# A change to a kernel

A Trainium2 kernel in raw Bass. Each change is traced through the code before it is run; then its result is given, and at the end why.

## The inputs

From the reference program:

~~~python
D_MODEL = 1024
BATCH = 1
SEQ = 1024
DEPTH = 1
CHUNK = 64
Q_BLOCK = 128
MIX_WIDTH = D_MODEL
MLA_HEADS = 4
QK_NOPE_DIM = 128
QK_ROPE_DIM = 64
V_HEAD_DIM = 128
Q_LORA_RANK = 256
KV_LORA_RANK = 128
MLA_WIDTH = MLA_HEADS * V_HEAD_DIM
POOL_WIDTH = MIX_WIDTH - MLA_WIDTH
POOL_WINDOWS = (2, 4, 8, 16)
POOL_GROUPS = len(POOL_WINDOWS)
POOL_GROUP_DIM = POOL_WIDTH // POOL_GROUPS
IN_COLS = Q_LORA_RANK + KV_LORA_RANK + QK_ROPE_DIM + POOL_WIDTH
D_FF = ((8 * D_MODEL + 3 * 256 - 1) // (3 * 256)) * 256
ROPE_THETA = 10000.0
EPS = 1e-6
SM_SCALE = (QK_NOPE_DIM + QK_ROPE_DIM) ** -0.5
N_MOD = 6
kernel_name = "hybrid_mla_pool_adaln_block"
_drawn_inputs = setup_inputs
def setup_inputs(seed: int = 0) -> dict:
    key = jax.random.key(seed)
    ks = jax.random.split(key, 24)
    f32 = jnp.float32
    nrm = lambda k, shape, s: jax.random.normal(k, shape, f32) * s
    gain = lambda k, shape: 1.0 + 0.05 * jax.random.normal(k, shape, f32)
    x = jax.random.normal(ks[0], (BATCH, SEQ, D_MODEL), f32)
    c = jax.random.normal(ks[1], (BATCH, D_MODEL), f32)
    offset = jax.random.randint(ks[2], (BATCH, 1), 0, 8192, dtype=jnp.int32)
    positions = offset + jnp.arange(SEQ, dtype=jnp.int32)[None, :]
    return {
        "x": x,
        "c": c,
        "positions": positions,
        "w_ada": nrm(ks[3], (DEPTH, D_MODEL, N_MOD * D_MODEL), 0.5 * D_MODEL ** -0.5),
        "b_ada": nrm(ks[4], (DEPTH, N_MOD * D_MODEL), 0.02),
        "g_mix": gain(ks[5], (DEPTH, D_MODEL)),
        "w_in": nrm(ks[6], (DEPTH, D_MODEL, IN_COLS), D_MODEL ** -0.5),
        "g_q": gain(ks[7], (DEPTH, Q_LORA_RANK)),
        "g_kv": gain(ks[8], (DEPTH, KV_LORA_RANK)),
        "w_uq": nrm(ks[9], (DEPTH, Q_LORA_RANK, MLA_HEADS, QK_NOPE_DIM + QK_ROPE_DIM), Q_LORA_RANK ** -0.5),
        "w_uk": nrm(ks[10], (DEPTH, KV_LORA_RANK, MLA_HEADS, QK_NOPE_DIM), KV_LORA_RANK ** -0.5),
        "w_uv": nrm(ks[11], (DEPTH, KV_LORA_RANK, MLA_HEADS, V_HEAD_DIM), KV_LORA_RANK ** -0.5),
        "w_pool": nrm(ks[12], (DEPTH, POOL_GROUPS, POOL_GROUP_DIM, POOL_GROUP_DIM), POOL_GROUP_DIM ** -0.5),
        "pool_scale": gain(ks[13], (DEPTH, POOL_WIDTH)),
        "w_o": nrm(ks[14], (DEPTH, MIX_WIDTH, D_MODEL), MIX_WIDTH ** -0.5),
        "g_ffn": gain(ks[15], (DEPTH, D_MODEL)),
        "w_gate": nrm(ks[16], (DEPTH, D_MODEL, D_FF), D_MODEL ** -0.5),
        "w_up": nrm(ks[17], (DEPTH, D_MODEL, D_FF), D_MODEL ** -0.5),
        "w_down": nrm(ks[18], (DEPTH, D_FF, D_MODEL), D_FF ** -0.5),
        "g_final": gain(ks[19], (D_MODEL,)),
    }
def setup_inputs(seed=0):
    import zlib
    import numpy as np
    out = dict(_drawn_inputs(seed))
    spreads = {}
    factors = {'g_mix': 5.294,
     'g_q': 8.0,
     'g_kv': 8.0,
     'w_uk': 2.846,
     'pool_scale': 5.703,
     'g_ffn': 3.862}
    for name, (base, spread) in spreads.items():
        noise = np.random.default_rng([zlib.crc32(name.encode()), seed]).standard_normal(out[name].shape)
        drawn = base * np.exp(spread * noise) if base else spread * noise
        out[name] = __import__('jax').numpy.asarray(drawn.astype(out[name].dtype))
    for name, factor in factors.items():
        out[name] = (out[name] * factor).astype(out[name].dtype)
    return out
~~~

## The kernel

This version passes the check below. Parts that the changes do not touch are left out, as marked.

~~~python
from contextlib import ExitStack
import numpy as np
import concourse.bass as bass
from concourse import mybir
ALU = mybir.AluOpType
ACT = mybir.ActivationFunctionType
AX = mybir.AxisListType
F32 = mybir.dt.float32
F32R = mybir.dt.float32r
BF16 = mybir.dt.bfloat16
I32 = mybir.dt.int32
P = 128
SEQ = 1024
D = 1024
KT = D // P
NT = SEQ // P
HALF = 512
# ... lines 18 to 28 left out
PADW = 16
# ... lines 30 to 42 left out
KB = 1024
# ... lines 44 to 51 left out
def hybrid_block(nc, x, c, positions, w_ada, b_ada, g_mix, w_in, g_q, g_kv, w_uq, w_uk, w_uv,
# ... lines 53 to 57 left out
    def at(name, kb, shape, dt=F32):
        return nc.alloc_sbuf_tensor_at(name, shape, dt, offset=base + int(kb * KB))
# ... lines 60 to 63 left out
    U = at("U", 0, [P, GROUPS, PADW + SEQ])
    UR = at("UR", 0, [P, GROUPS, PADW + SEQ], F32R)
    WIN = at("WIN", 16.25, [P, 2, PADW + SEQ])
    ropeK = at("ropeK", 16.25, [P, 2, NT, 2, RH])
    ropeQ = at("ropeQ", 16.25, [P, 2, HEADS, 2, RH])
    QRD = at("QRD", 18.25, [P, 3, HEADS, 2, ROPE])
    WP = at("WP", 24.5, [P, 2, GROUPS, P], F32R)
    WPraw = at("WPraw", 26.5, [P, GROUPS, P])
    HT = at("HT", 32, [P, 2, KT, SEQ], F32R)
    HTf = at("HTf", 64, [P, KT, SEQ])
    ADA0 = at("ADA0", 32, [P, 4, 4, HALF])
    QRAW = at("QRAW", 32, [P, NT, HEADS, ROPE])
    QN = at("QN", 40, [P, 2, 2, HALF], F32R)
    POOLHI = at("POOLHI", 64, [P, GROUPS, SEQ], F32R)
    QS = at("QS", 64, [P, HEADS, SEQ], F32R)
    WTM = at("WTM", 96, [P, 2, KT, TM], F32R)
    WTMraw = at("WTMraw", 110, [P, KT, TM])
    LT = at("LT", 96, [P, 3, 2, SEQ], F32R)
    PR = at("PR", 96, [P, HEADS, SEQ])
    WUV = at("WUV", 120, [P, 2, HEADS, VD], F32R)
    WUVraw = at("WUVraw", 122, [P, HEADS, VD])
    WU = at("WU", 124, [P, 2, 2, KT, P], F32R)
    WUraw = at("WUraw", 124, [P, 2, 2, KT, P])
    ADAS = at("ADAS", 124, [P, 4, 4, HALF])
    QLhi = at("QLhi", 124, [P, HEADS, SEQ], F32R)
    QLlo = at("QLlo", 156, [P, HEADS, SEQ], F32R)
    ADA1 = at("ADA1", 140, [P, 2, 4, HALF])
    WUQ = at("WUQ", 140, [P, 2, 2, HEADS, NOPE + ROPE], F32R)
    WUQraw = at("WUQraw", 146, [P, 2, HEADS, NOPE + ROPE])
    WUK = at("WUK", 152, [P, 2, HEADS, LAT], F32R)
    WUKraw = at("WUKraw", 152, [P, HEADS, NOPE])
# ... lines 95 to 100 stand in the diff
    COS = at("COS", 192, [P, NT, RH])
    SIN = at("SIN", 193, [P, NT, RH])
    GQ = at("GQ", 194, [P, QR])
    GKV = at("GKV", 195, [P, LAT])
    ROWS = at("ROWS", 195.5, [P, P])
    ANG = at("ANG", 176, [P, NT, RH])
    TURN = at("TURN", 177, [P, NT, RH])
    SHALF = at("SHALF", 178, [P, NT, RH])
    SQUART = at("SQUART", 179, [P, NT, RH])
    SHROW = at("SHROW", 180, [P, 2, HALF])
    QH0 = at("QH0", 124, [P, HEADS, 2, HALF], F32R)
    QL0 = at("QL0", 156, [P, HEADS, 2, HALF], F32R)
    WO0lo = at("WO0lo", 140, [P, KT, HALF], F32R)
    WO0raw = at("WO0raw", 140, [P, KT, HALF])
    WO1hi = at("WO1hi", 96, [P, KT, HALF], F32R)
    WO1_KB = [112 + 2 * k for k in range(6)] + [124, 176]
    WO1lo = [at(f"WO1lo{k}", kb, [P, HALF], F32R) for k, kb in enumerate(WO1_KB)]
    WO1raw = [at(f"WO1raw{k}", kb, [P, HALF]) for k, kb in enumerate(WO1_KB)]
    WOhi = [[(QH0, QL0)[k // 4][:, k % 4, 1, :] for k in range(KT)], [WO1hi[:, k, :] for k in range(KT)]]
    WOlo = [[WO0lo[:, k, :] for k in range(KT)], [WO1lo[k][:] for k in range(KT)]]
    WOraw = [[WO0raw[:, k, :] for k in range(KT)], [WO1raw[k][:] for k in range(KT)]]
    MIX = [at("MIX0", 203.8125, [P, HALF]), at("MIX1", 205.8125, [P, HALF])]
    JUNK2 = at("JUNK2", 180, [P, SEQ])
    XN = at("XN", 184, [P, 2, D])
    MODACC = at("MODACC", 32, [P, 4, 2, HALF])
    MODRING = [at(f"MODRING{i}", kb, [P, HALF]) for i, kb in enumerate((48, 50, 203.8125, 205.8125))]
    HB = at("HB", 128, [P, 2, 3, HK, HALF], F32R)
    HBf = at("HBf", 128, [P, 2, 3, HK, HALF])
    W12 = at("W12", 0, [P, 2, 2, KT, P], F32R)
    W12raw = at("W12raw", 0, [P, 2, 2, KT, P])
    W12first = at("W12first", 136, [P, 2, KT, P])
# ... lines 132 to 144 left out
    RE = [at(f"RE{e}", kb, [P, 2, 2, HALF], F32R) for e, kb in enumerate(RING_KB)]
    REraw = [at(f"REraw{e}", kb, [P, 2, 2, HALF]) for e, kb in enumerate(RING_KB)]
    XD = [at(f"XD{t}", kb, [P, D]) for t, kb in enumerate([56, 60, 80, 84, 88, 92, 24, 28])]
# ... lines 148 to 158 left out
    def small(name, n, dt=F32):
        nonlocal o
        t = at(name, o, [P, n], dt)
        o += (4 * n + 31) // 32 * 32 / KB
# ... lines 163 to 168 left out
    CS = small("CS", KT)
# ... lines 170 to 191 left out
    names = """c_in rows_in pos_in freq_in gq_in gkv_in gt_in wp_in wuv_in wuq_in wuk_in gfin_in out_done
        pool_const act_silu ang_ready sin_ready trig_ready dve_step pool_step
        ss1 rs1 xn1 t1 gt_zero acc_done sh1_rows sh1_out sh1_sum colsum modcols gt_ready rowsT
        hmod h_hi h_ready wtm_hi wtm_ready tm_done tm_out tm_norm kr_ready ckv_hi ckv_ready
        wu_hi wu_ready u_done u_out windowed pooled lt_T lt_hi lt_lo pool_hi pool_lo wp_hi wp_ready pm_done pm_y pm_hi pm_lo
        wuq_hi wuq_ready wukT wuk_hi wuk_ready wuv_hi wuv_ready
        qr_done qr_raw qr_rot qr_dup qr_T qr_hi qr_lo qn_done qn_hi qn_lo ql_done ql_hi ql_lo
        s_done negmax exp_done rsum p_norm p_T pt_hi pt_lo pv_done ol_hi ol_lo op_done y_hi y_lo
        wo_hi wo_ready mix_done mix_gated x_new ss2 rs2 xn2 t2 ev2 h2_hi h2_ready
        t_add x_out0 x_out1 x_out2 w12_in w34_in w_sum w_hi w_ready prod copied c_add silu h_done
        tw_in tw_sum tw_out a11_out a22_out s_out a12_out""".split()
    S = {n: sem(n) for n in names}
    x_in = [sem(f"x_in{t}") for t in range(NT)]
    sc1_in = [sem(f"sc1_in{i}") for i in range(4)]
    sh1_in = [sem(f"sh1_in{i}") for i in range(4)]
    ada_in = [sem(f"ada_in{i}") for i in range(2)]
    wtm_in = [sem(f"wtm_in{i}") for i in range(4)]
    S["wtm0"], S["wtm1"], S["wtm2"] = wtm_in[0], wtm_in[1], wtm_in[2]
    wu_in = [sem(f"wu_in{i}") for i in range(2)]
    wo_in = [sem(f"wo_in{i}") for i in range(4)]
    B = {}
    def counted_on(name, of, so_far):
        S[name], B[name] = S[of], so_far
    counted_on("d_hi", "lt_hi", NT)
    counted_on("d_ready", "lt_lo", NT)
    counted_on("d_tile", "tm_done", NT)
    counted_on("d_copied", "tm_out", NT)
    counted_on("d_add", "tm_norm", NT)
    counted_on("xd_part", "h_ready", NT)
    counted_on("xd_rest", "h_hi", NT)
    counted_on("ss3", "hmod", NT)
    counted_on("rs3", "kr_ready", 1)
    counted_on("xd_gain", "lt_T", NT)
    counted_on("fin", "xn1", NT)
    counted_on("fin_act", "t1", NT)
    counted_on("w12first_in", "wtm0", 16)
    counted_on("w12first_hi", "wp_hi", 1)
    counted_on("w12next_in", "wtm2", 16)
# ... lines 230 to 235 stand in the diff
    ring_in = [(x_in[e], 32) if e < NT else ((sc1_in + sh1_in)[e - NT], 16) for e in range(16)]
    x_d = x.rearrange("b (t p) d -> (b t) p d", p=P)
    out_d = out.rearrange("b (t p) d -> (b t) p d", p=P)
    ada_d = w_ada.rearrange("l (p t) n -> p (l t) n", t=KT)
    win_d = w_in.rearrange("l (k p) n -> p (l k) n", p=P)
    gate_d = w_gate.rearrange("l (k p) n -> p (l k) n", p=P)
    up_d = w_up.rearrange("l (k p) n -> p (l k) n", p=P)
    down_d = w_down.rearrange("l (f p) n -> p (l f) n", p=P)
    xs_d = nc.dram_tensor("x_scratch", (NT, P, D), F32, kind="Internal").ap()
    hs_d = nc.dram_tensor("h_scratch", (7, NC, P, HALF), F32, kind="Internal").ap()
    ts_d = nc.dram_tensor("t_scratch", (4, NC, P, HALF), F32, kind="Internal").ap()
    wo_d = w_o.rearrange("l (k p) n -> p (l k) n", p=P)
    wuq_d = w_uq.rearrange("l (k p) h d -> p (l k) h d", p=P)
    DVE_CHUNKS = (2, 3, 4, 5, 10, 11)
    N_PIECES = 2 * len(DVE_CHUNKS)
# ... lines 251 to 258 stand in the diff
        return ap.rearrange("p a b -> p (a b)")
    def tok(t):
        return slice(t * P, (t + 1) * P)
    def half(i):
        return slice(i * HALF, (i + 1) * HALF)
    BLOCKS = list(range(NT - 1, -1, -1))
    UNITS = [(n_, h, j0) for n_ in range(NT) for h in range(HEADS) for j0 in range(0, BLOCKS[n_] + 1, 4)]
    def units(n_, h):
        return [(q, j0, min(4, BLOCKS[n_] + 1 - j0)) for q, (a, b, j0) in enumerate(UNITS) if (a, b) == (n_, h)]
    def units_done(n_, h):
        return units(n_, h)[-1][0] + 1
    PM_IN_BLOCK = ((), (0,), (1,), (2, 3), (4, 5), (6,), (7,), ())
    GORDER = list(range(GROUPS - 1, -1, -1))
    WO1_ORDER = (0, 4, 1, 5, 2, 6, 3, 7)
    P_ORDER = (1, 2, 6, 5, 7, 3, 4)
    STAGES = [(0, 1), (0, 2), (1, 1), (1, 2)] + [(n, p) for n in range(2) for p in P_ORDER[2:]]
    STAGES += [(n, p) for n in range(2, NC) for p in P_ORDER]
    STAGES = [(n, p, m) for n, p in STAGES for m in range(2)]
    STAGE_AT = {q: z for z, q in enumerate(STAGES)}
    SLOT = {6: 0, 5: 1, 7: 2, 3: 3}
    def after(n, p, m):
        return STAGE_AT[n, p, m] + 1
    def w_of(n, p, part, m, k):
        if p in SLOT:
            return WS[:, SLOT[p], part, m, k, :]
        if p == 4:
            return W22[:, part, m, k, :]
        return (W12next if n == 1 else W12)[:, part, m, k + (HK if p == 2 else 0), :]
    def h_of(p, part, k):
        if p in (4, 6, 7):
            return HB[:, part, {6: 0, 7: 1, 4: 2}[p], k, :]
        return HT[:, part, k + (HK if p in (2, 3) else 0), half(1 if p in (3, 5) else 0)]
    LO_ORDER = [(1, 2, 6, 5, 4, 7, 3), (6, 5, 7, 3, 4)] + [(5, 7, 1, 6, 3, 2, 4)] * (NC - 2)
    HI_ORDER = [(6, 5, 4, 7, 3), (5, 6, 7, 3, 4)] + [(1, 5, 6, 7, 3, 4)] * (NC - 2)
    def count(orders, n, p):
        return sum(len(o_) for o_ in orders[:n]) + orders[n].index(p) + 1
    def w_ready_at(n, p):
        return count(LO_ORDER, n, p)
    def w_hi_at(n, p):
        return count(HI_ORDER, n, 1 if p == 2 else p)
    SUM_AT = [{5: 1, 6: 2, 3: 3, 7: 4}] + [{5: 4 * n + 1, 6: 4 * n + 2, 7: 4 * n + 3, 3: 4 * n + 4} for n in range(1, NC)]
    D_ORDER = (1, 2, 6, 5, 7, 3, 4)
    STEPS = [(p, i) for p in D_ORDER for i in range(NC)]
    N_RING = len(RING_KB)
    HS = {p: z for z, p in enumerate((1, 2, 3, 4, 5, 6, 7))}
    TS = {5: 0, 6: 1, 7: 2, 4: 3}
    D_BASE = {p: 4 if p in (1, 6, 5, 3) else 0 for p in D_ORDER}
    D_BLOCKS = [(p, b) for p in D_ORDER for b in (((0, 3), (3, 11)) if p == D_ORDER[-1] else ((0, 3), (3, 7), (7, 11)))]
    def block_of(s):
        p, i = STEPS[s]
        return next(z for z, (q, (a, b)) in enumerate(D_BLOCKS) if q == p and a <= i < b)
    def tile_done(p, j):
        return 4 * max(z for z, (q, _) in enumerate(D_BLOCKS) if q == p) + j + 1
    def last_step(p):
        return NC * (D_ORDER.index(p) + 1) - 1
    block = enter(nc.Block())
    @block.sync
# ... lines 316 to 324 stand in the diff
        def load_sh1(j):
            sp.dma_start(ADAS[:, j], ada_source(j // 2, j % 2)).then_inc(sh1_in[j], 16)
        def load_x(t):
            sp.dma_start(X[:, t, :], x_d[t]).then_inc(x_in[t], 16)
        load_sh1(0)
        load_ada(0)
        for src, r, n in ((b_ada, 0, 48), (g_mix, ROW_MIX, 8), (g_ffn, ROW_FFN, 8), (pool_scale, ROW_POOL, 4)):
            sp.dma_start(ROWS[r:r + n, :], src.rearrange("l (r n) -> (l r) n", n=P)).then_inc(S["rows_in"], 16)
        sp.dma_start(POSI[:], positions.rearrange("b (t p) -> p (b t)", p=P), allow_slow_non_contiguous=True).then_inc(S["pos_in"], 16)
        sp.dma_start(FREQ[:], freqs.partition_broadcast(P)).then_inc(S["freq_in"], 16)
        load_sh1(1)
        load_ada(1)
        load_sh1(2)
        load_ada(2)
        load_sh1(3)
        load_x(0)
        load_ada(3)
        for t in range(1, 4):
            load_x(t)
        for i in range(4):
            sp.dma_start(WTMraw[:, 2 * i:2 * i + 2, :], win_d[:, 2 * i:2 * i + 2, 0:TM]).then_inc(wtm_in[i], 16)
        for t in range(4, NT):
            load_x(t)
        sp.dma_start(GQ[:], g_q.rearrange("l n -> (l n)").partition_broadcast(P)).then_inc(S["gq_in"], 16)
        sp.dma_start(GKV[:], g_kv.rearrange("l n -> (l n)").partition_broadcast(P)).then_inc(S["gkv_in"], 16)
        sp.wait_ge(S["gt_zero"], 1)
        sp.dma_start(GT1[0:1, :], b_ada[:, 2 * D:3 * D]).then_inc(S["gt_in"], 16)
        def load_wu(i):
            g = GORDER[i]
            sp.dma_start(WUraw[:, i % 2, LO], win_d[:, :, TM + g * P:TM + (g + 1) * P]).then_inc(wu_in[i % 2], 16)
        sp.wait_ge(S["sh1_rows"], 1)
        load_wu(0)
        load_wu(1)
        load_ada(4)
        load_ada(5)
        sp.wait_ge(S["t1"], NT)
        sp.dma_start(WPraw[:], w_pool.rearrange("l g c d -> c (l g) d")).then_inc(S["wp_in"], 16)
        load_ada(6)
        load_ada(7)
        sp.wait_ge(S["tm_done"], NT)
        sp.dma_start(WUVraw[:], w_uv.rearrange("l c h v -> c (l h) v")).then_inc(S["wuv_in"], 16)
        sp.wait_ge(S["u_done"], 2)
# ... lines 367 to 378 stand in the diff
            ch, t = 6 + q // KT, q % KT
            sp.dma_start(MODRING[q % 4][:], ada_d[:, t, ch * HALF:(ch + 1) * HALF]).then_inc(mod_in[q % 4], 16)
        for n_, tiles in ((4, (7, 6, 3, 2)), (NT, (5, 4))):
            sp.wait_ge(S["pv_done"], n_)
            for t in tiles:
                load_x(t)
        sp.wait_ge(S["op_done"], NT)
        for k in WO1_ORDER:
            sp.dma_start(WOraw[1][k], wo_d[:, k, half(1)]).then_inc(wo_in[k % 4], 16)
        load_x(1)
        load_x(0)
        def load_w12(n):
            for m, src in enumerate((gate_d, up_d)):
                sp.dma_start(W12raw[:, LO, m], src[:, :, n * P:(n + 1) * P]).then_inc(S["w12_in"], 16)
        def load_w34(n):
            for m, src in enumerate((gate_d, up_d)):
                sp.dma_start(W34raw[:, m], src[:, :, (n + NC) * P:(n + NC + 1) * P]).then_inc(S["w34_in"], 16)
        def x_away(t, s):
            sp.wait_ge(S["xn2"], t + 1)
            sp.dma_start(xs_d[t], X[:, t, :]).then_inc(s, 16)
        sp.wait_ge(S["mix_done"], NT)
        for m, src in enumerate((gate_d, up_d)):
            sp.dma_start(W12first[:, m], src[:, :, 0:P]).then_inc(S["w12first_in"], 16)
        for t in range(4):
            x_away(t, S["x_out0"])
        for t in (4, 5):
            x_away(t, S["x_out1"])
        sp.wait_ge(S["x_out1"], 32)
        load_w34(0)
        x_away(6, S["x_out2"])
        sp.wait_ge(S["mix_done"], 2 * NT)
        for m, src in enumerate((gate_d, up_d)):
# ... lines 411 to 523 left out
    def _(pool):
# ... lines 525 to 537 left out
        for t in range(PADW):
# ... lines 539 to 555 left out
        pool.memset(U[:, :, 0:PADW], 0.0)
# ... lines 557 to 566 left out
        pool.memset(WIN[:, :, 0:PADW], 0.0).then_inc(S["kr_ready"], 1)
# ... lines 568 to 574 left out
        for i, g in enumerate(GORDER):
# ... lines 576 to 578 left out
            for s in range(g + 1):
                then(pool.tensor_tensor(dst[:, PADW:], src[:, PADW:], src[:, PADW - 2 ** s:PADW + SEQ - 2 ** s], ALU.add))
# ... lines 581 to 584 left out
            then(pool.tensor_tensor(src[:, PADW:PADW + w], src[:, PADW:PADW + w], INV[:, 0:w], ALU.mult))
            pool.tensor_scalar(src[:, PADW:PADW + w], src[:, PADW:PADW + w], float(w), 0.0, ALU.mult, ALU.add).then_inc(S["windowed"], 1)
# ... lines 587 to 600 left out
        for i, t in enumerate(BLOCKS):
            rotate(i, t)
        pool.wait_ge(S["ql_done"], 2 * HEADS)
        for q in range(N_MOD):
            ch, t = divmod(q, KT)
            acc, buf, cs = MODACC[:, ch, 0, :], MODRING[q % 4][:], CS[:, t:t + 1]
            pool.wait_ge(mod_in[q % 4], 16 * (q // 4 + 2))
            if t == 0:
                pool.tensor_scalar(acc, buf, cs, 0.0, ALU.mult, ALU.add).then_inc(S["mod_step"], 1)
            else:
                then(pool.tensor_scalar(buf, buf, cs, 0.0, ALU.mult, ALU.add))
                pool.tensor_tensor(acc, acc, buf, ALU.add).then_inc(S["mod_step"], 1)
# ... lines 613 to 625 left out
        for m, t in enumerate(BLOCKS):
# ... lines 627 to 680 left out
        pool.wait_ge(S["gt_ready"], 4)
# ... lines 682 to 696 left out
    def _(act):
        act.wait_ge(S["c_in"], 16)
# ... lines 699 to 719 left out
                           accum_out=SS[:, 8 + t:9 + t]).then_inc(S["tm_out"], 1)
            act.wait_ge(S["tm_out"], t + 1)
        squares1(0)
        act.wait_ge(S["sh1_rows"], 1)
        act.activation(SHROW[0:1], PS[0:1, 4:6, :], ACT.Copy).then_inc(S["sh1_out"], 1)
        for t in range(1, 4):
            squares1(t)
        for t in range(NT):
            modulate1(t)
            if t < 4:
                squares1(t + 4)
            if t >= 3:
                tm_out(t - 3)
        for t in range(NT - 3, NT):
            tm_out(t)
        def u_out(i):
            g = GORDER[i]
            for hf in range(2):
                act.wait_ge(S["u_done"], 2 * i + hf + 1)
                act.activation(U[:, g, PADW + hf * HALF:PADW + (hf + 1) * HALF], PS[:, hf, :], ACT.Copy).then_inc(S["u_out"], 1)
        def lt_hi(t):
            act.wait_ge(S["lt_T"], t + 1)
            b = 2 + t % 4
            act.activation(LT[:, :, HI, tok(t)], PS[:, b, 0:3 * P].rearrange("p (k n) -> p k n", k=3), ACT.Copy)
            act.activation(KRT[:, HI, tok(t)], PS[:, b, 3 * P:], ACT.Copy).then_inc(S["lt_hi"], 1)
        def pooled_hi(i):
            g = GORDER[i]
            act.wait_ge(S["pooled"], i + 1)
            act.wait_ge(S["u_done"], 2 * GROUPS)
            act.activation(POOLHI[:, g], U[:, g, PADW:], ACT.Copy).then_inc(S["pool_hi"], 1)
        u_out(0)
# ... lines 751 to 756 stand in the diff
        act.wait_ge(S["wuq_in"], 16)
        act.activation(WUQ[:, HI].rearrange("p k h d -> p (k h d)"), WUQraw[:].rearrange("p k h d -> p (k h d)"),
                       ACT.Copy).then_inc(S["wuq_hi"], 1)
        u_out(3)
        act.wait_ge(S["wukT"], 1)
        act.activation(WUK[:, HI].rearrange("p h c -> p (h c)"), PS[:, 6, :], ACT.Copy).then_inc(S["wuk_hi"], 1)
        for i, t in enumerate(BLOCKS):
            act.wait_ge(S["qr_done"], i + 1)
            act.activation(QRAW[:, t].rearrange("p h d -> p (h d)"), PS[:, 2 + i % 2, 0:HEADS * ROPE], ACT.Copy).then_inc(S["qr_raw"], 1)
            if i % 2 == 1:
                pooled_hi(i // 2)
        def pm_y(m):
            g, hf = GORDER[m // 2], m % 2
            act.wait_ge(S["pm_done"], m + 1)
            act.activation(HTf[:, 4 + g, half(hf)], PS[:, m % 2, :], ACT.Copy,
                           scale=COLS[:, ROW_POOL + g:ROW_POOL + g + 1]).then_inc(S["pm_y"], 1)
        def ql_hi(i):
            hf, h = 1 - i // 4, i % 4
            act.wait_ge(S["ql_done"], i + 1)
            act.activation(QLhi[:, h, half(hf)], PS[:, 6 + i % 2, :], ACT.Copy).then_inc(S["ql_hi"], 1)
        def qr_twice(i):
            act.wait_ge(S["qr_rot"], i + 1)
            act.activation(QRD[:, i % 3, :, 1], QRD[:, i % 3, :, 0], ACT.Copy).then_inc(S["qr_dup"], 1)
        for m in range(8):
            pm_y(m)
            if m in (3, 5, 7):
                qr_twice((m - 3) // 2)
        for i, t in enumerate(BLOCKS):
            act.wait_ge(S["qn_done"], i + 1)
            if i >= 2:
                act.wait_ge(S["ql_done"], i - 1)
# ... lines 788 to 1000 left out
        def d_copy(p, dst):
            for j in range(4):
                act.wait_ge(S["d_tile"], B["d_tile"] + tile_done(p, j))
                if p == 6 and j == 0:
                    act.wait_ge(S["acc_done"], N_PIECES)
# ... lines 1006 to 1030 left out
            act.wait_ge(S["rs3"], B["rs3"] + 2 + j)
            act.wait_ge(S["xd_gain"], B["xd_gain"] + j + 1)
            act.activation(XD[4 + j][:, half(1)], XD[4 + j][:, half(1)], ACT.Copy, scale=RS3[:, 4 + j:5 + j]).then_inc(S["fin_act"], 1)
    @block.vector
    def _(dve):
        steps = 0
        def then(ins):
            nonlocal steps
            steps += 1
            ins.then_inc(S["dve_step"], 1)
            dve.wait_ge(S["dve_step"], steps)
        def inverse_root(res, ss, cols, width, done):
            v, r, rt, ri = VAR[:, 0:cols], RS[:, 0:cols], RT[:, 0:cols], RI[:, 0:cols]
            if res is not None:
                r = res
            then(dve.tensor_scalar(v, ss, 1.0 / width, EPS, ALU.mult, ALU.add))
            if cols == 1:
                dve.tensor_scalar(VHALF[:], v, -0.5, None, ALU.mult)
            then(dve.tensor_scalar(ri, v.bitcast(I32), 1, None, ALU.logical_shift_right))
            then(dve.tensor_scalar(r.bitcast(I32), ri, -1.0, RSQRT_MAGIC, ALU.mult, ALU.add))
            for step in range(3):
                if cols == 1:
                    then(dve.tensor_scalar(rt, r, r, VHALF[:], ALU.mult, ALU.mult))
                else:
                    then(dve.tensor_tensor(rt, r, r, ALU.mult))
                    then(dve.scalar_tensor_tensor(rt, rt, -0.5, v, ALU.mult, ALU.mult))
                ins = dve.scalar_tensor_tensor(r, rt, 1.5, r, ALU.add, ALU.mult)
                if step < 2:
                    then(ins)
            ins.then_inc(done, 1)
        def accumulate(j):
            buf, s, v = ada_piece(j)
            o_, kh = divmod(j, 2)
            ch = DVE_CHUNKS[o_]
            dve.wait_ge(s, v)
            gate_sum = ch in (4, 5, 10, 11)
            if gate_sum:
                dve.wait_ge(S["gt_in"], 16 if ch < 6 else 32)
                acc = (GT1 if ch < 6 else GT2)[:, half(ch % 2)]
            else:
                acc = ACC[:, ch % 2]
                if kh == 0 and o_ >= 2:
# ... lines 1073 to 1082 stand in the diff
            dve.wait_ge(S["acc_done"], j + 1)
        def xn1(t):
            dve.tensor_scalar(X[:, t, :], X[:, t, :], RS[:, t:t + 1], None, ALU.mult).then_inc(S["xn1"], 1)
        def lo(out_, full, hi, ready):
            dve.tensor_tensor(out_, full, hi.bitcast(F32), ALU.subtract).then_inc(ready, 1)
        dve.wait_ge(S["act_silu"], 1)
        accumulate(0)
        dve.wait_ge(S["pos_in"], 16)
        dve.wait_ge(S["freq_in"], 16)
        then(dve.tensor_copy(POSF[:], POSI[:]))
        for t in range(NT):
            ins = dve.tensor_scalar(ANG[:, t, :], FREQ[:], POSF[:, t:t + 1], None, ALU.mult)
        then(ins)
        for turns in (4096.0, 1.0):
            then(dve.tensor_scalar(TURN[:], ANG[:], float(1 / (2 * np.pi * turns)), ROUND_MAGIC, ALU.mult, ALU.add))
            then(dve.tensor_scalar(TURN[:], TURN[:], -ROUND_MAGIC, None, ALU.add))
            for part in two_pi_parts():
                ins = dve.scalar_tensor_tensor(ANG[:], TURN[:], -part * turns, ANG[:], ALU.mult, ALU.add)
                then(ins)
        dve.sem_inc(S["ang_ready"], 1)
        for j in range(1, 4):
            accumulate(j)
        dve.wait_ge(S["rowsT"], 1)
        dve.tensor_copy(COLS[:], PS[:, 6, 0:N_ROWS])
        def roots1(t0):
            dve.wait_ge(S["ss1"], t0 + 2)
            inverse_root(RS[:, t0:t0 + 2], SS[:, t0:t0 + 2], 2, D, S["rs1"])
            dve.wait_ge(S["rs1"], t0 // 2 + 1)
            xn1(t0)
            xn1(t0 + 1)
        def h_lo(t):
# ... lines 1114 to 1131 left out
                roots1(t + 3)
        def wu_lo(g):
            dve.wait_ge(S["wu_hi"], g + 1)
            lo(flat(WU[:, g % 2, LO]), flat(WUraw[:, g % 2, LO]), flat(WU[:, g % 2, HI]), S["wu_ready"])
        def gate(n_):
            dve.wait_ge(S["colsum"], (3, 4, 9, 10)[n_])
            gt = GT1 if n_ < 2 else GT2
            dve.tensor_copy(gt[:, half(n_ % 2)], PS[:, 6 + n_ % 2 if n_ < 2 else n_ % 2, :]).then_inc(S["gt_ready"], 1)
        wu_lo(0)
        wu_lo(1)
        accumulate(4)
        accumulate(5)
        dve.wait_ge(S["sin_ready"], 1)
        then(dve.tensor_tensor(COS[:], SHALF[:], SHALF[:], ALU.mult))
        then(dve.tensor_scalar(COS[:], COS[:], -2.0, 1.0, ALU.mult, ALU.add))
        then(dve.tensor_tensor(SIN[:], SQUART[:], SQUART[:], ALU.mult))
        then(dve.tensor_scalar(SIN[:], SIN[:], -4.0, 2.0, ALU.mult, ALU.add))
        dve.tensor_tensor(SIN[:], SIN[:], SHALF[:], ALU.mult).then_inc(S["trig_ready"], 1)
        dve.wait_ge(S["tm_out"], NT)
        inverse_root(None, SS[:, 0:8], 8, QR, S["rs1"])
        dve.wait_ge(S["rs1"], 5)
        dve.wait_ge(S["gq_in"], 16)
        dve.wait_ge(S["gkv_in"], 16)
        for t in range(NT):
            ins = dve.scalar_tensor_tensor(TMO[:, t, 0:QR], TMO[:, t, 0:QR], RS[:, t:t + 1], GQ[:], ALU.mult, ALU.mult)
        then(ins)
        inverse_root(None, SS[:, 8:16], 8, LAT, S["rs1"])
        dve.wait_ge(S["rs1"], 6)
        for t in range(NT):
            dve.scalar_tensor_tensor(TMO[:, t, QR:QR + LAT], TMO[:, t, QR:QR + LAT], RS[:, t:t + 1], GKV[:],
                                     ALU.mult, ALU.mult).then_inc(S["tm_norm"], 1)
# ... lines 1163 to 1168 stand in the diff
            dve.tensor_tensor(LT[:, :, LO, tok(t)], PS[:, b, 0:3 * P].rearrange("p (k n) -> p k n", k=3),
                              LT[:, :, HI, tok(t)].bitcast(F32), ALU.subtract)
            lo(KRT[:, LO, tok(t)], PS[:, b, 3 * P:], KRT[:, HI, tok(t)], S["lt_lo"])
        def pooled(i):
            g = GORDER[i]
            dve.wait_ge(S["windowed"], i + 1)
            sums = WIN[:, (0, 1, 0, 1)[g], PADW:]
            dve.scalar_tensor_tensor(U[:, g, PADW:], sums, 1.0 / 2 ** (g + 1), U[:, g, PADW:],
                                     ALU.mult, ALU.subtract).then_inc(S["pooled"], 1)
        lt_lo(0)
# ... lines 1179 to 1202 stand in the diff
            lo(UR[:, g, PADW:], U[:, g, PADW:], POOLHI[:, g], S["pool_lo"])
        pool_lo(0)
        pool_lo(1)
        pooled(3)
        dve.wait_ge(S["wuk_hi"], 1)
# ... lines 1208 to 1213 stand in the diff
            lo(HT[:, LO, 4 + g, half(hf)], HTf[:, 4 + g, half(hf)], HT[:, HI, 4 + g, half(hf)], S["pm_lo"])
        def ql_lo(i):
            hf, h = 1 - i // 4, i % 4
            dve.wait_ge(S["ql_hi"], i + 1)
            lo(QLlo[:, h, half(hf)], PS[:, 6 + i % 2, :], QLhi[:, h, half(hf)], S["ql_lo"])
        for i, t in enumerate(BLOCKS):
            dve.wait_ge(S["qn_hi"], i + 1)
            lo(QN[:, i % 2, LO], PS[:, 4 + i % 2, :], QN[:, i % 2, HI], S["qn_lo"])
            if i >= 1:
                ql_lo(i - 1)
            dve.wait_ge(S["qr_hi"], i + 1)
            lo(QS[ROPE:P, :, tok(t)], PS[ROPE:P, 2 + i % 2, :].rearrange("p (h n) -> p h n", h=HEADS),
               QS[ROPE:P, :, tok(t)], S["qr_lo"])
        def row_max(n_, h):
            m = 4 * n_ + h
            dve.wait_ge(S["s_done"], m + 1)
            sl = 2 * (h % 2)
            then(dve.tensor_reduce(NEGM[:, m:m + 1], flat(PS[:, sl:sl + 2, :])[:, 0:(BLOCKS[n_] + 1) * P], AX.X, ALU.max))
            dve.tensor_scalar(NEGM[:, m:m + 1], NEGM[:, m:m + 1], -SCALE, None, ALU.mult).then_inc(S["negmax"], 1)
        def inv_sum(m):
            if m < 0:
                return
            dve.wait_ge(S["exp_done"], m + 1)
            dve.reciprocal(RSUM[:, m:m + 1], SUM[:, m:m + 1]).then_inc(S["rsum"], 1)
        def turned_lo(n_, h):
            for q, j0, nj in units(n_, h):
                dve.wait_ge(S["pt_hi"], q + 1)
                dve.tensor_tensor(PT[:, LO, j0:j0 + nj, h, :],
                                  PS[:, 4 + q % 2, 0:nj * P].rearrange("p (j n) -> p j n", j=nj),
                                  PT[:, HI, j0:j0 + nj, h, :].bitcast(F32), ALU.subtract).then_inc(S["pt_lo"], 1)
        def latent_lo(n_):
# ... lines 1245 to 1302 left out
        HALVES1 = (slice(HALF, HALF + 2 * P), slice(HALF + 2 * P, SEQ))
# ... lines 1304 to 1504 left out
        for z in range(N_RING, len(STEPS)):
            d_lo(z)
            if z in (17, 19, 24, 27):
                accumulate({17: 8, 19: 9, 24: 10, 27: 11}[z])
            if z == last_step(2) + 12:
                d_sum(2, DP1, 0)
            if z == last_step(5) + 8:
                gate(2)
                gate(3)
# ... lines 1514 to 1538 left out
    def _(pe):
        def product(ps, terms):
            terms = list(terms)
            for n_, (l, r) in enumerate(terms):
# ... lines 1543 to 1545 left out
        def col_sum(o_):
            ch = DVE_CHUNKS[o_]
            pe.wait_ge(S["acc_done"], 2 * o_ + 2)
            if ch in (4, 5, 10, 11):
                gt, bank = (GT1, 6 + ch % 2) if ch < 6 else (GT2, ch % 2)
                if ch == 4:
                    pe.wait_ge(S["modcols"], 1)
                pe.matmul(PS[:, bank, :], ONES[:], gt[:, half(ch % 2)], start=True, stop=True).then_inc(S["colsum"], 1)
                return
            col = 4 * ch
            for j in range(4):
                ins = pe.matmul(PS[:, 7, col + j:col + j + 1], ACC[:, ch % 2, j * P:(j + 1) * P], ONES[:, 0:1], start=True, stop=True)
            ins.then_inc(S["colsum"], 1)
# ... lines 1559 to 1567 left out
        col_sum(0)
# ... lines 1569 to 1572 left out
        col_sum(1)
# ... lines 1574 to 1582 left out
        for t in range(NT):
            if t < NT - 2:
                turn_x1(t + 2)
            pe.wait_ge(S["h_ready"], t + 1)
            if t >= 2:
                pe.wait_ge(S["tm_out"], t - 1)
            for k in range(KT):
                if t == 0 and k % 2 == 0:
                    pe.wait_ge(S["wtm_ready"], k // 2 + 1)
                for p, (a, b) in enumerate(PASSES):
                    ins = pe.matmul(PS[:, 4 + t % 2, 0:TM], HT[:, a, k, tok(t)], WTM[:, b, k, :],
                                    start=(k == 0 and p == 0), stop=(k == KT - 1 and p == 2))
            ins.then_inc(S["tm_done"], 1)
        def pool_group(i):
            pe.wait_ge(S["wu_ready"], i + 1)
            for hf in range(2):
                if i >= 1:
                    pe.wait_ge(S["u_out"], 2 * i - 1 + hf)
                product(PS[:, hf, :], [(WU[:, i % 2, a, k, :], HT[:, b, k, half(hf)]) for k in range(KT) for a, b in PASSES]
                        ).then_inc(S["u_done"], 1)
        def turn_latents(t):
            pe.wait_ge(S["tm_norm"], NT)
            pe.wait_ge(S["kr_ready"], 1)
            if t >= 4:
                pe.wait_ge(S["lt_lo"], t - 3)
            for i, c0 in enumerate((0, P, QR, QR + LAT)):
                ins = pe.transpose(PS[:, 2 + t % 4, i * P:(i + 1) * P], TMO[:, t, c0:c0 + P], IDENT[:])
            ins.then_inc(S["lt_T"], 1)
        pool_group(0)
        pool_group(1)
        for t in range(4):
            turn_latents(t)
# ... lines 1615 to 1625 stand in the diff
        pe.wait_ge(S["wuq_ready"], 1)
        pe.wait_ge(S["lt_lo"], NT)
        for i, t in enumerate(BLOCKS):
            if i >= 2:
                pe.wait_ge(S["qr_raw"], i - 1)
            product(PS[:, 2 + i % 2, 0:HEADS * ROPE].rearrange("p (h d) -> p h d", h=HEADS),
                    [(LT[:, k, a, tok(t)], WUQ[:, b, k, :, NOPE:]) for k in range(2) for a, b in PASSES]).then_inc(S["qr_done"], 1)
        pe.wait_ge(S["wp_ready"], 1)
        pe.wait_ge(S["u_out"], 2 * GROUPS)
        pool_parts = {HI: POOLHI, LO: UR}
        for m in range(2 * GROUPS):
            g, hf = GORDER[m // 2], m % 2
            pe.wait_ge(S["pool_lo"], m // 2 + 1)
            if m >= 2:
                pe.wait_ge(S["pm_y"], m - 1)
            product(PS[:, m % 2, :], [(WP[:, a, g, :], POOLHI[:, g, half(hf)] if b == HI else UR[:, g, PADW + hf * HALF:PADW + (hf + 1) * HALF])
                                      for a, b in PASSES]).then_inc(S["pm_done"], 1)
        def q_nope(i):
            hf, h = 1 - i // 4, i % 4
            if i == 0:
                pe.wait_ge(S["wuk_ready"], 1)
            if i >= 2:
                pe.wait_ge(S["qn_lo"], i - 1)
            product(PS[:, 4 + i % 2, :], [(WUQ[:, a, k, h, 0:NOPE], LT[:, k, b, half(hf)]) for k in range(2) for a, b in PASSES]
                    ).then_inc(S["qn_done"], 1)
# ... lines 1651 to 1656 stand in the diff
        def turn_rope(i):
            pe.wait_ge(S["qr_dup"], i + 1)
            pe.wait_ge(S["qr_raw"], NT)
            if i >= 2:
                pe.wait_ge(S["qr_lo"], i - 1)
# ... lines 1662 to 1667 stand in the diff
                q_latent(i - 1)
            turn_rope(i)
        QL = (QLhi, QLlo)
        def scores(n_, h):
            b = BLOCKS[n_]
            m = 4 * n_ + h
            if m == 0:
                pe.wait_ge(S["ql_lo"], 4)
                pe.wait_ge(S["qr_lo"], 4)
                pe.wait_ge(S["pm_y"], 8)
            elif m == 1:
                pe.wait_ge(S["qr_lo"], NT)
            elif m == 16:
                pe.wait_ge(S["ql_lo"], 8)
            if m >= 2:
                pe.wait_ge(S["exp_done"], m - 1)
            for c0 in range(0, b + 1, 4):
                nk = min(4, b + 1 - c0)
                ks = slice(c0 * P, (c0 + nk) * P)
                bank = PS[:, 2 * (h % 2) + c0 // 4, 0:nk * P]
                q = tok(b)
                terms = [(QL[a_][:, h, q], LT[:, 2, b_, ks]) for a_, b_ in PASSES]
                terms += [(QS[:, h, q], KRT[:, a_, ks]) for a_ in (HI, LO)]
                diag = c0 + nk == b + 1
                for z, (l, r) in enumerate(terms):
                    ins = pe.matmul(bank, l, r, start=(z == 0), stop=(z == 4 and not diag))
                if diag:
                    ins = pe.matmul(bank[:, (nk - 1) * P:nk * P], MASKQ[:], MASKK[:], start=False, stop=True)
            ins.then_inc(S["s_done"], 1)
        def turn_p(n_, h):
            pe.wait_ge(S["p_norm"], 4 * n_ + h + 1)
# ... lines 1699 to 1771 left out
        def stage(n, p, m):
# ... lines 1773 to 1802 left out
            for z, (l, r) in enumerate(terms):
# ... lines 1804 to 1811 left out
        for b_, (p, (a0, a1)) in enumerate(D_BLOCKS):
            if (p, a0) == (5, 3):
                pe.wait_ge(S["d_add"], B["d_add"] + 4)
                col_sum(4)
                col_sum(5)
            for j in range(4):
                if a0 == 0:
# ... lines 1819 to 1828 left out
                    if p == 7 and j < 2:
                        pe.wait_ge(S["gt_ready"], 4)
                for i in range(a0, a1):
# ... lines 1832 to 1834 left out
                    for x_, (a, b) in enumerate(PASSES):
# ... lines 1836 to 1843 left out
def kernel(**inputs):
# ... lines 1845 to 1855 left out
    args.append(nc.dram_tensor("out", (1, SEQ, D), F32, kind="ExternalOutput").ap())
# ... lines 1857 to 1859 left out
~~~

## The check

Each version is built for the chip and then run in the instruction-level simulator with its race detector on. The run must end, and the outputs must be finite and agree with the reference within bounds. A version can fail by a data race, a semaphore race, a deadlock, NaN or inf, wrong values, a read of memory that it has not written, or a refusal by the build. The simulator fills memory that was never written with NaN and refuses most reads of bytes that still belong to an earlier tile. The race detector takes semaphore waits and drains, with what follows from them, as order. Queue order serves between TensorE's matmuls and transposes, except in the row-tile case below; on another engine it does not order a compute instruction's write after an earlier compute instruction's read, whatever the distance. It also counts as data races, when nothing orders them, two engines on one PSUM bank and 32-partition quadrant, reads included; two matmuls from different row tiles of one tiling mode into one bank and quadrant; and two Pool instructions in which different Q7 cores both read or both write the same 16 partitions, the cores being counted from each operand's start partition. A wait on an engine's compute instruction covers its earlier compute instructions. Most reads of SBUF or PSUM bytes last written under another tensor's name are refused, padding included.

## Change 1, to the kernel above

~~~diff
--- before.py
+++ after.py
@@ -95,6 +95,7 @@
     TMO = at("TMO", 156, [P, NT, TMW])
     JUNK = at("JUNK", 188, [P, SEQ])
     ACC = at("ACC", 172, [P, 2, HALF])
+    GTP = [at(f"GTP{i}", kb, [P, 2, HALF]) for i, kb in enumerate((PADW * 4 / KB, (2 * PADW + SEQ) * 4 / KB, 172, 203.8125))]
     OL = at("OL", 172, [P, 2, HALF], F32R)
     CKV = at("CKV", 176, [P, 2, NT, LAT], F32R)
     KRT = at("KRT", 184, [P, 2, SEQ], F32R)
@@ -230,6 +231,8 @@
     counted_on("w12next_hi", "wuv_hi", 1)
     counted_on("w12next_ready", "wp_ready", 1)
     counted_on("xd_in", "wtm1", 16)
+    counted_on("gt6_in", "freq_in", 16)
+    counted_on("gt7_in", "c_in", 16)
     counted_on("mod_step", "windowed", GROUPS)
     mod_in = [wtm_in[3], S["wuv_in"], S["wuq_in"], S["wuk_in"]]
     N_MOD = 4 * KT
@@ -251,8 +254,10 @@
     def ada_piece(j):
         if j < 4:
             return ADA0[:, j], sc1_in[j], 16
+        if j in (6, 7):
+            return None, S[f"gt{j}_in"], B[f"gt{j}_in"] + 32
         ring = ADA1 if j < 8 else ADA3
-        return ring[:, j % 2], ada_in[j % 2], 16 * ((j - 4) // 2 + 1)
+        return ring[:, j % 2], ada_in[j % 2], 16 * (1 if j < 8 else (j - 4) // 2)
     def ada_source(ch, kh):
         return ada_d[:, 4 * kh:4 * kh + 4, ch * HALF:(ch + 1) * HALF]
     def flat(ap):
@@ -316,9 +321,14 @@
     def _(sp):
         def load_ada(j):
             buf, s, _ = ada_piece(j)
+            if j in (6, 7):
+                for i in range(2):
+                    k = 4 * (j - 6) + 2 * i
+                    sp.dma_start(GTP[2 * (j - 6) + i][:], ada_d[:, k:k + 2, 5 * HALF:6 * HALF]).then_inc(s, 16)
+                return
             if j == 4:
                 sp.wait_ge(S["sh1_rows"], 1)
-            if j >= 4:
+            if j >= 8:
                 sp.wait_ge(S["acc_done"], j - 1)
             sp.dma_start(buf, ada_source(DVE_CHUNKS[j // 2], j % 2)).then_inc(s, 16)
         sp.dma_start(CT[:], c.rearrange("b (p t) -> p (b t)", t=KT)).then_inc(S["c_in"], 16)
@@ -367,12 +377,13 @@
         load_wu(2)
         sp.wait_ge(S["u_done"], 4)
         load_wu(3)
-        sp.wait_ge(S["acc_done"], 8)
+        sp.wait_ge(S["acc_done"], 6)
         sp.dma_start(WUQraw[:], wuq_d).then_inc(S["wuq_in"], 16)
         sp.dma_start(WUKraw[:], w_uk.rearrange("l c h d -> c (l h) d")).then_inc(S["wuk_in"], 16)
         sp.wait_ge(S["ql_done"], 8)
         for i in range(4):
             sp.dma_start(WO0raw[:, 2 * i:2 * i + 2, :], wo_d[:, 2 * i:2 * i + 2, half(0)]).then_inc(wo_in[i], 16)
+        sp.wait_ge(S["acc_done"], 8)
         for q in range(N_MOD):
             if q >= 4:
                 sp.wait_ge(S["mod_step"], B["mod_step"] + q - 3)
@@ -751,6 +762,7 @@
         u_out(1)
         for t in range(4):
             lt_hi(t)
+        act.wait_ge(S["acc_done"], 7)
         u_out(2)
         for t in range(4, NT):
             lt_hi(t)
@@ -1073,10 +1085,11 @@
                     dve.wait_ge(S["colsum"], o_ - 1)
             for t in range(4):
                 cs = CS[:, 4 * kh + t:4 * kh + t + 1]
+                row = GTP[2 * (j - 6) + t // 2][:, t % 2, :] if j in (6, 7) else buf[:, t, :]
                 if not gate_sum and kh == 0 and t == 0:
-                    ins = dve.tensor_scalar(acc, buf[:, t, :], cs, None, ALU.mult)
+                    ins = dve.tensor_scalar(acc, row, cs, None, ALU.mult)
                 else:
-                    ins = dve.scalar_tensor_tensor(acc, buf[:, t, :], cs, acc, ALU.mult, ALU.add)
+                    ins = dve.scalar_tensor_tensor(acc, row, cs, acc, ALU.mult, ALU.add)
                 if t < 3:
                     then(ins)
             ins.then_inc(S["acc_done"], 1)
@@ -1163,6 +1176,7 @@
         wu_lo(2)
         dve.wait_ge(S["ckv_hi"], 1)
         lo(CKV[:, LO], TMO[:, :, QR:QR + LAT], CKV[:, HI], S["ckv_ready"])
+        accumulate(6)
         def lt_lo(t):
             dve.wait_ge(S["lt_hi"], t + 1)
             b = 2 + t % 4
@@ -1179,24 +1193,21 @@
         lt_lo(1)
         lt_lo(2)
         lt_lo(3)
-        accumulate(6)
         wu_lo(3)
         dve.wait_ge(S["wp_hi"], 1)
         lo(flat(WP[:, LO]), flat(WPraw[:]), flat(WP[:, HI]), S["wp_ready"])
         dve.wait_ge(S["wuv_hi"], 1)
         lo(flat(WUV[:, LO]), flat(WUVraw[:]), flat(WUV[:, HI]), S["wuv_ready"])
-        accumulate(7)
         pooled(0)
         for t in range(4, NT):
             lt_lo(t)
             if t == 5:
                 pooled(1)
-        gate(0)
-        gate(1)
         dve.wait_ge(S["wuq_hi"], 1)
         lo(WUQ[:, LO].rearrange("p k h d -> p (k h d)"), WUQraw[:].rearrange("p k h d -> p (k h d)"),
            WUQ[:, HI].rearrange("p k h d -> p (k h d)"), S["wuq_ready"])
         pooled(2)
+        accumulate(7)
         def pool_lo(i):
             g = GORDER[i]
             dve.wait_ge(S["pool_hi"], i + 1)
@@ -1208,6 +1219,8 @@
         lo(WUK[:, LO].rearrange("p h c -> p (h c)"), PS[:, 6, :], WUK[:, HI].rearrange("p h c -> p (h c)"), S["wuk_ready"])
         pool_lo(2)
         pool_lo(3)
+        gate(0)
+        gate(1)
         def pm_lo(m):
             g, hf = GORDER[m // 2], m % 2
             dve.wait_ge(S["pm_hi"], m + 1)
@@ -1615,11 +1628,8 @@
         pool_group(2)
         for t in range(4, NT):
             turn_latents(t)
-        col_sum(2)
-        col_sum(3)
         pool_group(3)
         pe.wait_ge(S["wuk_in"], 16)
-        pe.wait_ge(S["gt_ready"], 2)
         for h in range(HEADS):
             ins = pe.transpose(PS[:, 6, h * P:(h + 1) * P], WUKraw[:, h, :], IDENT[:])
         ins.then_inc(S["wukT"], 1)
@@ -1651,6 +1661,8 @@
         def q_latent(i):
             h = i % 4
             pe.wait_ge(S["qn_lo"], i + 1)
+            if i < 2:
+                pe.wait_ge(S["gt_ready"], 2 - i)
             if i >= 2:
                 pe.wait_ge(S["ql_lo"], i - 1)
             product(PS[:, 6 + i % 2, :], [(WUK[:, a, h, :], QN[:, i % 2, b, :]) for a, b in PASSES]).then_inc(S["ql_done"], 1)
@@ -1662,6 +1674,9 @@
             for h in range(HEADS):
                 ins = pe.transpose(PS[:, 2 + i % 2, h * P:(h + 1) * P], QRD[:, i % 3, h].rearrange("p a d -> p (a d)"), IDENT[:])
             ins.then_inc(S["qr_T"], 1)
+        pe.wait_ge(S["wuk_ready"], 1)
+        col_sum(2)
+        col_sum(3)
         for i in range(NT):
             q_nope(i)
             if i >= 1:
~~~

### Trace

**Step 1. Hunks in order.**
- H1 adds GTP0..3, each `[P, 2, HALF]` (4096 B), at 0.0625, 4.125, 172 and 203.8125 KB.
- H2 adds `gt6_in` on `freq_in` and `gt7_in` on `c_in`, both with base 16.
- H3: `ada_piece` returns None for j = 6, 7. The ring counts for j ≥ 8 drop by one turn.
- H4: `load_ada` for 6 and 7 issues two DMAs each. The `acc_done` wait now applies only to j ≥ 8.
- H5: SP waits `acc_done` 6 (was 8) before WUQraw, and 8 before MODRING.
- H6: ACT waits `acc_done` 7 before `u_out(2)`.
- H7: `accumulate` picks `row` from GTP.
- H8-H10: `accumulate(6)` moves before `lt_lo(0)`, `accumulate(7)` after `pooled(2)`, and the gates after `pool_lo(3)`.
- H11-H13: PE's `col_sum(2)` and `col_sum(3)` move after the pool products, behind `wuk_ready`. The `gt_ready` wait moves into `q_latent`.

**Step 2. Do GTP0 and GTP1 touch U's pads?** One U group is (16+1024)*4 = 4160 B. GTP0 starts at 64 B and ends at 4160. GTP1 starts at 1056*4 = 4224 and ends at 8320. The pads are 0..64, 4160..4224, 8320..8384 and 12480..12544. `pool.memset(U[:, :, 0:PADW], 0.0)` therefore shares no byte with them. GTP0 is exactly the body of U group 0, and GTP1 that of group 1.

**Step 3. Who writes those bodies next?** GORDER is 3, 2, 1, 0. `u_out(0)` and `u_out(1)` write groups 3 and 2, from byte 8384 upward. `u_out(2)` writes group 1 and `u_out(3)` group 0. `act.wait_ge(S["acc_done"], 7)` stands before `u_out(2)`. `accumulate(6)` increments `acc_done` to 7 on its last instruction, and its first three run through `then`. Both writes follow the reads, and they rewrite every body byte under U before the window adds read it.

**Step 4. What held the low bytes before?** X's declaration is left out. The reload order and the `x_away` order suggest that it starts at 0. `load_ada(6)` follows `sp.wait_ge(S["t1"], NT)`, the wait that also guards WPraw. Each tile passes squares, root, `xn1` and then the turn that `t1` appears to count, so the last count has all X accesses behind it. The incrementing line of `t1` is left out.

**Step 5. GTP2 over ACC.** ACC is used only where `gate_sum` is false, which is chunks 2 and 3, j = 0..3. Chunks 4, 5, 10 and 11 go to GT1 and GT2. PE's last reads of ACC are in `col_sum(1)`, ahead of the loop with `turn_x1(t + 2)`, which issues tile 7 at t = 5. The `t1` count of 8 comes after those reads. TMO, with transposed columns up to 512, spans 156..172 and stops short of GTP2. CKV starts at 176. OL is for attention, beyond `q_latent`, which needs the gates and hence `acc_done` 8.

**Step 6. GTP3 at 203.8125..207.8125.** This is the range of MIX0/MIX1 and MODRING[2], [3], so the footprint does not grow. MODRING[2] and [3] are loaded with no `mod_step` wait at q = 2 and 3, so they could overwrite piece 7. The new `sp.wait_ge(S["acc_done"], 8)` directly before that loop orders them after the reads. Some declarations are left out; none printed uses the range earlier.

**Step 7. Indices.** j = 6: k = 0 and 2, into GTP0 and GTP1. j = 7: k = 4 and 6, into GTP2 and GTP3. The columns are 5*HALF..6*HALF, which is DVE_CHUNKS[3] = 5. In `accumulate(6)` kh = 0, so t = 0, 1 read GTP0 and t = 2, 3 read GTP1 with CS columns 0..3. In `accumulate(7)`, t = 3 reads `GTP[3][:, 1, :]`, row 7, with CS column 7. Every row gets its own factor. The operands are plain fp32 SBUF.

**Step 8. Semaphore values.** `c_in` is 16 after CT, and two DMAs bring it to 48; the wait is 16+32 = 48. `freq_in` runs the same way. Two DMAs share one semaphore, but the wait asks for the full total, so no partial count passes. Could the old waits for 16 be met by the new increments? ACT's `c_in` wait precedes the silu work and DVE's `freq_in` wait precedes `xn1`. Both lie before `t1` = NT, which SP waits for first. Ring: j = 4 gives `ada_in[0]` 16, j = 8 waits (8-4)//2 = 2, giving 32, and j = 10 waits 48. j = 5, 9 and 11 give 16, 32 and 48. All agree with the loads left.

**Step 9. Dropped acc_done wait for j = 4, 5.** ADA1 is 140..156, over ADAS 124..156. SP waits `sh1_rows` before both. ADA0 at 32..64 does not overlap ADA1, and each ADA1 slot is now used once, so `acc_done` 3 or 4 protected nothing here.

**Step 10. WUQraw earlier.** WUQraw at 146..152 and WUKraw at 152..154 lie over ADA1. Its last reader is `accumulate(5)`, so `acc_done` 6 suffices. ACT's write of WUQ[HI] at 140..146 follows `wuq_in`, hence the same wait.

**Step 11. PSUM banks 6 and 7.** The `wukT` transposes write bank 6, now without `gt_ready`. The earlier printed reader of bank 6 is DVE's COLS copy, which precedes `wu_lo`; PE waited `wu_ready` in `pool_group`. ACT and then DVE read bank 6 up to `wuk_ready`, and PE waits that before `col_sum(2)` writes bank 6. `col_sum(3)` writes bank 7 after `modcols`. Pool products use banks 0/1, rope 2/3, q_nope 4/5. At `q_latent(0)` the wait is `gt_ready` 2, covering both gate reads; at i = 1 the wait for 1 is already met. From i = 2, `ql_lo` guards.

**Step 12. Can the new order deadlock?** ACT's stop for `acc_done` 7 needs DVE past `wu_lo(2)` and the CKV split. Their `wu_hi` and `ckv_hi` producers are on Pool lines left out; if those sat behind the third window there would be a cycle. `pool_group(2)` itself needs `wu_hi` 3 before `u_out(2)`, so that one cannot. `ckv_hi` needs only normalised TMO, and room for it exists before the window loop. Piece 6's DMA needs only `t1`.

DVE's `gate(0)` waits `colsum` 3. PE reaches it after `wuq_ready`, `lt_lo` 8, four `pool_lo`, `wp_ready` and `wuk_ready`, all earlier in DVE's program. PE also needs `pm_y` from ACT, whose interleaved `qr_twice` wants Pool's rotations of QRAW, not `pm_lo`. `col_sum` needs `acc_done` 6 and 8, and `accumulate(7)` comes before `pool_lo(0)`. SP's `ql_done` 8 follows the gates with no loop back.

**Step 13. Weighing.** No printed line gives a race, a miscount or a cycle. The riskiest access is piece 6 inside U's bodies, closed by ACT's wait for `acc_done` 7 and by the exact 64-byte pad offsets. Next is GTP3 against MODRING, closed by the moved `acc_done` 8. Remaining doubt lies in unseen Pool order (a deadlock) and unseen allocations near 203.8 KB. The forecast is that it will pass.

Verdict before the run: it passes the check (chance of passing: 88 in 100).

### Result

The version passed the check. It also gave the right result on a Trainium2 chip.

## Why change 1 passed

A near version failed with a semaphore race:

~~~text
SemaphoreRace: DVE (I-3389) waits for semaphore $244 ada_in0 >= 16, which can be met by SP (I-262) (incremented it to 16) and also by SP (I-266) (incremented it to 32): on hardware the wait may pass after either.
~~~

From that version to this one (the hunks that bear on the fault; 4 others are left out):

~~~diff
--- before.py
+++ after.py
@@ -233,4 +232,5 @@
     counted_on("w12next_ready", "wp_ready", 1)
     counted_on("xd_in", "wtm1", 16)
+    counted_on("gt6_in", "freq_in", 16)
     counted_on("gt7_in", "c_in", 16)
     counted_on("mod_step", "windowed", GROUPS)
@@ -255,8 +255,8 @@
         if j < 4:
             return ADA0[:, j], sc1_in[j], 16
-        if j == 6:
-            return GTP6[:], ada_in[0], 32
+        if j in (6, 7):
+            return None, S[f"gt{j}_in"], B[f"gt{j}_in"] + 32
         ring = ADA1 if j < 8 else ADA3
-        return ring[:, j % 2], ada_in[j % 2], 16 * ((j - 4) // 2 + 1)
+        return ring[:, j % 2], ada_in[j % 2], 16 * (1 if j < 8 else (j - 4) // 2)
     def ada_source(ch, kh):
         return ada_d[:, 4 * kh:4 * kh + 4, ch * HALF:(ch + 1) * HALF]
@@ -321,10 +321,10 @@
     def _(sp):
         def load_ada(j):
-            if j == 7:
+            buf, s, _ = ada_piece(j)
+            if j in (6, 7):
                 for i in range(2):
-                    sp.dma_start(GTP7[i][:], ada_d[:, 4 + 2 * i:6 + 2 * i, DVE_CHUNKS[3] * HALF:(DVE_CHUNKS[3] + 1) * HALF]
-                                 ).then_inc(S["gt7_in"], 16)
+                    k = 4 * (j - 6) + 2 * i
+                    sp.dma_start(GTP[2 * (j - 6) + i][:], ada_d[:, k:k + 2, 5 * HALF:6 * HALF]).then_inc(s, 16)
                 return
-            buf, s, _ = ada_piece(j)
             if j == 4:
                 sp.wait_ge(S["sh1_rows"], 1)
~~~

The easiest break was semaphore counting, because `load_ada(6)` lost its wait `acc_done` 5. In the kernel before the change, that wait put piece 6's increment after `accumulate(4)`, and so after DVE's wait for `ada_in[0]` >= 16.

The near version still returned `ada_in[0], 32` for j = 6. SP's wait for `t1` comes before that DMA, but `accumulate(4)` comes later in DVE's program, so `t1` says nothing about its wait. The message names DVE waiting for `ada_in0 >= 16` and two SP increments, to 16 and to 32. These are pieces 4 and 6: the near version's `ada_piece` gives `ada_in[0]` 16 for j = 4 and 32 for j = 6, and SP issues them in that order.

Here `return None, S[f"gt{j}_in"], B[f"gt{j}_in"] + 32` moves piece 6 to `freq_in`. DVE's old wait for 16 there precedes `xn1`, which feeds the `t1` count that SP awaits first. The new wait asks for 48, the full 16 + 32. `ada_in[0]` next rises at piece 8, after `acc_done` 7.

The deciding rule, that different increments must not be able to meet one wait, is in the message. The Trainium skill's DMA page adds that completion is not FIFO and that DMAs in flight on one semaphore can satisfy a wait early. Harm from the near version on a chip is not run.

The trace in hindsight. Step 8 decided it, with the totals 48, 48 and 16/32/48 and the order through `t1`; steps 2, 3, 5 and 6 covered the byte overlaps. Step 6 is false in one point: it says that MODRING[2] and [3] could overwrite piece 7 for want of a `mod_step` wait, and step 13 credits the moved `acc_done` 8 with closing this. SP's `ql_done` 8 just before already implies it, since `q_latent(0)` waits `gt_ready` 2 and DVE reaches the gates only after `accumulate(7)`; the moved wait is redundant there. Step 8 tested early increments only for `c_in` and `freq_in`; for `ada_in[0]` it compared totals and omitted that `load_ada(8)` waits `acc_done` 7, which keeps DVE's wait for 16 unambiguous. Steps 4 and 12 rested on left-out lines: X's place, who increments `t1`, and the Pool order. The pass settles the doubts about deadlock and about allocations near 203.8 KB for the simulator, and the correct chip run shows no harm in that run.

To carry over. When a reload loses its wait for the previous piece's consumer, check each earlier, smaller wait on its semaphore: some other order must put the new increment after that wait or after the increments that it counts, or that wait must ask for the full total, or the load needs another semaphore.
